# A change to a kernel

A Trainium2 kernel in raw Bass. Each change is traced through the code before it is run; then its result is given, and at the end why.

## The inputs

From the reference program:

~~~python
D_MODEL = 1024
BATCH = 1
SEQ = 128
DEPTH = 2
DEC_BATCH = 1
DEC_SEQ = 512
PAST_LEN = 128
GRID_W = 64
N_MIXERS = 2
N_ATTN_LAYERS = (DEPTH + 1) // 2
N_SSM_LAYERS = DEPTH // 2
N_HEADS = 16
N_KV_HEADS = 4
HEAD_DIM = 64
Q_WIDTH = N_HEADS * HEAD_DIM
KV_WIDTH = N_KV_HEADS * HEAD_DIM
WINDOW = 128
BLOCK = 128
ROPE_BASE = 10000.0
SSM_WIDTH = D_MODEL
SSM_GROUP = 16
N_GROUPS = SSM_WIDTH // SSM_GROUP
STATE = 64
SSM_CHUNK = 128
D_FF = -(-8 * D_MODEL // (3 * 256)) * 256
DN_ALPHA = (2 * DEPTH) ** 0.25
DN_BETA = (8 * DEPTH) ** -0.25
LN_EPS = 1e-5
NEG_INF = -1e30
kernel_name = "hybrid_swa_s5_diffusion_step"
~~~

The reference program's inputs, by name, type and shape:

~~~text
x_prompt: float32 [1, 128, 1024]
x_sample: float32 [1, 512, 1024]
cache_k: float32 [1, 1, 128, 4, 64]
cache_v: float32 [1, 1, 128, 4, 64]
state_ssm_re: float32 [1, 1, 2, 64, 64]
state_ssm_im: float32 [1, 1, 2, 64, 64]
c: float32 [1, 1024]
c_ctx: float32 [1024]
w_ada: float32 [2, 1024, 6144]
b_ada: float32 [2, 6144]
ln_g: float32 [2, 2, 1024]
ln_b: float32 [2, 2, 1024]
w_qkv: float32 [1, 1024, 1536]
w_o: float32 [1, 1024, 1024]
attn_sink: float32 [1, 16]
ssm_w_in: float32 [1, 1024, 1024]
ssm_lam_re: float32 [1, 2, 64, 64]
ssm_lam_im: float32 [1, 2, 64, 64]
ssm_log_dt: float32 [1, 2, 64]
ssm_b_re: float32 [1, 2, 64, 64, 16]
ssm_b_im: float32 [1, 2, 64, 64, 16]
ssm_c_re: float32 [1, 2, 64, 16, 64]
ssm_c_im: float32 [1, 2, 64, 16, 64]
ssm_d: float32 [1, 1024]
ssm_w_glu: float32 [1, 1024, 2048]
ssm_w_out: float32 [1, 1024, 1024]
ffn_w1: float32 [2, 1024, 2816]
ffn_w3: float32 [2, 1024, 2816]
ffn_w2: float32 [2, 2816, 1024]
~~~

## The kernel

This version passes the check below. Parts that the changes do not touch are left out, as marked.

~~~python
from contextlib import ExitStack, nullcontext
import numpy as np
import concourse.bass as bass
from concourse import mybir
ACT = mybir.ActivationFunctionType
ALU = mybir.AluOpType
F32 = mybir.dt.float32
F32R = mybir.dt.float32r
P = 128
D = 1024
KT = D // P
CTX = 128
LAT = 512
TOK = CTX + LAT
HALF = TOK // 2
FF = 2816
HEADS = 16
KV_HEADS = 4
HD = 64
GROUPS = 64
GCH = 16
STATE = 64
CHUNK = 8
NCHUNK = TOK // CHUNK
CCH = CTX // CHUNK
LCH = LAT // CHUNK
ALPHA = 4.0 ** 0.25
LN_EPS = 1e-5
SCALE = HD ** -0.5
NEG = -1e30
# ... lines 31 to 36 left out
for _ph, (_f0, _n) in enumerate(PHASES):
    STAGES += [(f"up0{_ph}", 2 * _n), (f"down0{_ph}", 8)]
STAGES += [("win", 8), ("glu", 16), ("wout", 8)]
for _ph, (_f0, _n) in enumerate(PHASES):
    STAGES += [(f"up1{_ph}", 2 * _n), (f"down1{_ph}", 8)]
BASE, COUNT = {}, {}
_at = 0
for _name, _n in STAGES:
    BASE[_name], COUNT[_name] = _at, _n
    _at += _n
PANELS = _at
ADA = 2 * MODQ
ADA_FIRST, ADA_SECOND = 2 * KT, MODQ + 2 * KT
ADA_SECOND_AT, ADA_THIRD_AT = BASE["wo"] + SLOTS, BASE["glu"] + SLOTS
def ada_before(name):
    return ADA_FIRST if name == "qkv" else ADA_SECOND if BASE[name] < BASE["glu"] else ADA
PAIRS_BEFORE, _at = {}, 0
for _name, _n in STAGES:
    PAIRS_BEFORE[_name] = _at
    if _name.startswith("up") or _name == "glu":
# ... lines 57 to 69 stand in the diff
    ang = np.stack([(t // 64).astype(np.float32)[:, None] * inv, (t % 64).astype(np.float32)[:, None] * inv])
    rope = np.zeros((2, P, LAT), np.float32)
    for p in range(P):
        axis, half, f = (p % HD) // 32, (p % 32) // 16, p % 16
        rope[0, p] = np.cos(ang[axis, :, f])
        rope[1, p] = np.sin(ang[axis, :, f]) * (1.0 if half else -1.0)
    return {"k_ident": ident, "k_masks": masks, "k_rope": rope}
class Chain:
    def __init__(self, eng, sem):
        self.eng, self.sem, self.n, self.i, self.per = eng, sem, 0, None, 0
    def value(self):
        return self.n if self.i is None else self.n + self.i * self.per
    def link(self, ins):
        self.n += 1
        ins.then_inc(self.sem, 1)
# ... lines 85 to 90 left out
def hybrid_step(nc, I, O):
    ctx = ExitStack()
    with ctx:
        def psum(name, shape):
            return ctx.enter_context(nc.psum_tensor(name, shape, F32))
        def sem(name):
            return ctx.enter_context(nc.semaphore(name))
        top = [((nc.sbuf_base + 63) // 64) * 64]
        def place(name, shape, dt=F32, at=None):
            size = int(np.prod(shape[1:])) * 4
            size = (size + 31) // 32 * 32
            where = top[0] if at is None else at
            t = nc.alloc_sbuf_tensor_at(name, shape, dt, offset=where)
            if at is None:
                top[0] += size
            return t, where + size
        def sb(name, shape, dt=F32):
            return place(name, shape, dt)[0]
        X = sb("X", [P, KT, TOK])
# ... lines 110 to 122 left out
        XH = sb("XH", [P, KT, TOK], F32R)
        XL = sb("XL", [P, KT, TOK], F32R)
        AR, AI = sb("AR", [P, 2, GROUPS]), sb("AI", [P, 2, GROUPS])
        H0, FINS = sb("H0", [P, 2, GROUPS]), sb("FINS", [P, 2, GROUPS])
        common_end = top[0]
        HH, e = place("HH", [P, KT, TOK], F32R, at=common_end)
        HL, e = place("HL", [P, KT, TOK], F32R, at=e)
        GT, e = place("GT", [P, 2, TOK], at=e)
        HT, ffn_end = place("HT", [P, 2, TOK], at=e)
        ACC, _e = place("ACC", [P, TOK], at=nc.sbuf_usable_end // 32 * 32 - 4 * TOK)
        SQ, e = place("SQ", [P, 2, TOK], at=common_end)
        YT, e = place("YT", [P, 2, TOK], at=e)
        XM, e = place("XM", [P, 2, TOK], at=e)
        RSTD, e = place("RSTD", [P, TOK], at=e)
        RT, e = place("RT", [P, TOK], at=e)
        STD, ln_end = place("STD", [P, TOK], at=e)
# ... lines 139 to 152 stand in the diff
        CV, e = place("CV", [P, 2 * P], at=e)
        SINK, e = place("SINK", [P, HEADS], at=e)
        STAT, e = place("STAT", [P, 8, 8], at=e)
        xh_at = common_end - 4 * 512 - 2 * KT * TOK * 4
        G, e = place("G", [P, 2, 2, 8, 9, GCH], at=xh_at)
        BTS, e = place("BTS", [P, 2, 8, 2, P], at=e)
        BBS, e = place("BBS", [P, 2, 2, 8, GCH], at=e)
        assert e <= common_end - 4 * 512
        Q1, e = place("Q1", [P, 8, 6, GCH], at=e)
        assert e <= common_end - 4 * 512
        acc_at = nc.sbuf_usable_end // 32 * 32 - 4 * TOK
        early = acc_at - 4 * (4 * GROUPS * GCH) - 4 * (4 * STATE + 8 * P + 12 * STATE + 8 + D)
        assert early >= ffn_end
        LAM, e = place("LAM", [GROUPS, 2, 2, STATE], at=early)
        ZR, e = place("ZR", [GROUPS, P], at=e)
# ... lines 168 to 197 left out
        ST, st_end = place("ST", [P, TOK // CHUNK + 2, 2, GROUPS], at=common_end + 4 * KT * TOK)
        UT, _e = place("UT", [P, KT, TOK], at=common_end + 4 * KT * TOK)
        YC, e = place("YC", [NCHUNK, 2, CHUNK, P], at=common_end + 4 * KT * TOK)
        YIN, e = place("YIN", [P, KT, TOK], at=e)
# ... lines 202 to 213 left out
        U_SCR = nc.dram_tensor("u_scratch", (D, TOK), F32, kind="Internal").ap()
        OUTN, _e = place("OUTN", [P, 2, D], at=common_end)
        assert e <= nc.sbuf_usable_end, (e, nc.sbuf_usable_end)
        PS = psum("PS", [P, 8, 512])
        PSF = PS[:, :, :].rearrange("p b n -> p (b n)")
        def halves(bank):
            return PS[:, bank:bank + 2, 0:HALF]
# ... lines 221 to 236 left out
        attn_in = sem("attn_in")
# ... lines 238 to 245 left out
        mt_in = sem("mt_in")
        mods_ps = sem("mods_ps")
        mods_read = sem("mods_read")
        ada_done = sem("ada_done")
        x_t = sem("x_t")
        x_ready = sem("x_ready")
        xm_ready = sem("xm_ready")
        xh_ready = sem("xh_ready")
        xl_ready = sem("xl_ready")
        ln_sum, ln_mean, ln_cent = sem("ln_sum"), sem("ln_mean"), sem("ln_cent")
        ln_sq, ln_sqsum, ln_std = sem("ln_sq"), sem("ln_sqsum"), sem("ln_std")
        ln_y, ln_x = sem("ln_y"), sem("ln_x")
        out_t, out_a, out_v = sem("out_t"), sem("out_a"), sem("out_v")
        out_dma = [sem(f"out_dma{u}") for u in range(2)]
        kv_out = sem("kv_out")
# ... lines 261 to 267 stand in the diff
             "in", "a", "v", "t", "g", "kern_ps", "ks_copied", "ks", "bp", "bpv", "bt_ps", "bt",
             "inc_ps", "inc_a", "inc_v", "scan_t", "scan", "ent_a", "ent_v", "y_ps", "y", "yt_ps",
             "fin_ps", "fin", "fin_out", "gelu", "gelu_hi", "gelu_lo")]
        cp_out, bt_out, ks_out = [[sem(f"s5_{x}_out{u}") for u in range(2)] for x in ("cp", "bt", "ks")]
        u_out, u_in = [[sem(f"s5_u_{x}{half}") for half in range(2)] for x in ("out", "in")]
        bt_in = [sem(f"s5_bt_in{u}") for u in range(2)]
        cp_in = [sem(f"s5_cp_in{u}") for u in range(2)]
        pchain = Chain(nc.gpsimd, pool_chain)
        def loop(eng, trips):
            return eng.Fori(0, trips) if trips > 1 else nullcontext(0)
        def panel_parts(name, i, u):
            full = RAW[:, u, :, :]
            if name == "qkv":
                w = I["w_qkv"][0].rearrange("(k p) n -> p k n", p=P)
                if isinstance(i, int) and i == 2:
                    return [(full, w[:, :, D + P * u:D + P * u + P])]
                return [(RAW[:, u, :, HD * h:HD * h + HD], w[:, :, bass.ds(512 * i + 256 * h + HD * u, HD)])
                        for h in range(2)]
            if name == "wo":
                w = I["w_o"][0].rearrange("(b h j d) n -> b h d j n", b=2, h=2, j=4)
                return [(RAW[HD * h:HD * h + HD, u, 4 * b:4 * b + 4, :], w[b, h][:, :, bass.ds(512 * i + P * u, P)])
                        for b in range(2) for h in range(2)]
            if name.startswith("up"):
                layer, ph = int(name[2]), int(name[3])
                w = I["ffn_w1" if u % 2 == 0 else "ffn_w3"][layer].rearrange("(k p) n -> p k n", p=P)
                return [(full, w[:, :, bass.ds(PHASES[ph][0] * P + 256 * i + P * (u // 2), P)])]
            if name.startswith("down"):
                layer, ph = int(name[4]), int(name[5])
                f0, n = PHASES[ph]
                w = I["ffn_w2"][layer].rearrange("(k p) n -> p k n", p=P)
                return [(RAW[:, u, 0:n, :], w[:, f0:f0 + n, bass.ds(512 * i + P * u, P)])]
            if name == "glu":
                w = I["ssm_w_glu"][0].rearrange("(k p) (v c n) -> p k v c n", p=P, v=2, n=P)
                src = w[:, :, 1 - u % 2, bass.ds(2 * i + u // 2, 1), :]
                return [(full, src.rearrange("p k a n -> p k (a n)"))]
            w = I["ssm_w_in" if name == "win" else "ssm_w_out"][0].rearrange("(k p) n -> p k n", p=P)
            return [(full, w[:, :, bass.ds(512 * i + P * u, P)])]
        def load_turn(sp, name, i, first=False, after_ada=0):
            for u in range(SLOTS):
# ... lines 307 to 309 left out
                elif not first:
# ... lines 311 to 318 left out
        def load_ada(sp, first, count, dense=None):
            layer, col = divmod(first, MODQ)
            w = I["w_ada"][layer].rearrange("(u k p) n -> u p k n", p=P, u=SLOTS)
            def body(i, peeled=False):
                for u in range(SLOTS):
                    if not peeled:
                        sp.wait_ge(ada_done, first + SLOTS * i + u - SLOTS + 1)
# ... lines 326 to 331 left out
            if dense is None:
# ... lines 333 to 338 left out
        def split_hi(n, u, ada, first=False):
            nc.scalar.wait_ge(raw_in[u], (n - u) * 16 + 64 + ada * 16)
            if not first:
                nc.scalar.wait_ge(pe_done, n - SLOTS + 1)
            nc.scalar.activation(WH[:, u], RAW[:, u], ACT.Copy).then_inc(hi_ready, 1)
        def split_lo(n, u):
            nc.vector.wait_ge(hi_ready, n + 1)
            nc.vector.tensor_tensor(WL[:, u], RAW[:, u], WH[:, u].bitcast(F32), ALU.subtract).then_inc(lo_ready, 1)
# ... lines 347 to 355 left out
        def pe_stage(pe, name, moving_h, moving_l, kt=KT, ready=None, count=0):
            base = BASE[name]
            def tile(u, k):
                for w, m, start, stop in ((WH, moving_h, k == 0, False), (WH, moving_l, False, False),
                                          (WL, moving_h, False, k == kt - 1)):
# ... lines 361 to 371 left out
            for k in range(kt):
                pe.wait_ge(ready, count + k + 1)
                for u in range(SLOTS):
                    ins = tile(u, k)
                    if k == kt - 1:
                        ins.then_inc(pe_done, 1)
            with loop(pe, COUNT[name] // SLOTS - 1) as i:
                for u in range(SLOTS):
                    split_panel(base + SLOTS * (i + 1) + u)
                    for k in range(kt):
                        ins = tile(u, k)
                    ins.then_inc(pe_done, 1)
        def pe_ada(pe, group, bank):
# ... lines 385 to 388 left out
            for k in range(2):
                for u in range(SLOTS):
                    if k == 0:
                        pe.wait_ge(raw_in[u], 64 * (group + 1) + 16 * before)
                    ins = nc.tensor.matmul(PS[QUAD * u:QUAD * u + QUAD, bank, :], SC[:, 2 * u + k, :],
# ... lines 394 to 397 left out
        ADA_PARTS = [(0, 0, 2, 3, 0), (0, 2, 6, 7, 0), (1, 0, 2, 7, P), (1, 2, 6, 7, 0)]
        GROUPS_IN = [4, 12, 16, 24]
        def act_rows(group, bank):
# ... lines 401 to 406 left out
            a.activation(ROWS[:, :], PS[:, bank, :], ACT.Copy).then_inc(rows_read, 1)
        def pool_ada(part):
            g = nc.gpsimd
            layer, first, end, bank, c0 = ADA_PARTS[part]
# ... lines 411 to 418 left out
            n = (end - first) * KT
            for s in range(2):
                for u in range(SLOTS):
                    row = (2 * u + s) * n
                    g.dma_start(MT[row % P:row % P + n, part % 2, row // P], M_SCR[layer, s, u].rearrange("(q p) -> q p", p=P)
                                [first * KT:end * KT, :]).then_inc(mt_in, 16)
# ... lines 425 to 437 left out
        def pe_mods(pe, part):
            layer, first, end, bank, c0 = ADA_PARTS[part]
            n = 2 * (end - first) * KT
# ... lines 441 to 443 left out
            for half, c in folds:
                ins = nc.tensor.matmul(PS[:, bank, c0:c0 + n], MT[:, part % 2, half, :], IDENT[:, c:c + n],
                                       start=((half, c) == folds[0]), stop=((half, c) == folds[-1]))
            ins.then_inc(mods_ps, 1)
        def pe_ffn(pe, layer, r):
            for ph, (_first, n) in enumerate(PHASES):
                up, down = f"up{layer}{ph}", f"down{layer}{ph}"
                pe_stage(pe, up, XH, XL, ready=xl_ready, count=r * KT)
# ... lines 452 to 465 left out
        v_link = vchain.link
        def act_gated(name, func):
            base = BASE[name]
            def body(i, last):
                for c in range(2):
# ... lines 471 to 477 left out
                    nc.scalar.activation(HH[:, bass.ds(2 * i + c, 1), :].rearrange("p a t -> p (a t)"),
                                         HT[:, c, :], ACT.Copy).then_inc(hid_hi, 1)
            stage_loop(nc.scalar, name, body)
        def dve_gated(name, pairs_before):
            base = BASE[name]
            def body(i, last):
                for c in range(2):
                    n = base + SLOTS * i + 2 * c
                    pair = pairs_before + 2 * i + c
                    nc.vector.wait_ge(silu_done, pair + 1)
                    nc.vector.wait_ge(pe_done, n + 2)
                    if pairs_before:
                        nc.vector.wait_ge(hid_lo, pair - 1)
# ... lines 491 to 495 left out
                    nc.vector.wait_ge(hid_hi, pair + 1)
                    one = bass.ds(2 * i + c, 1)
                    nc.vector.tensor_tensor(HL[:, one, :].rearrange("p a t -> p (a t)"), HT[:, c, :],
                                            HH[:, one, :].rearrange("p a t -> p (a t)").bitcast(F32),
                                            ALU.subtract).then_inc(hid_lo, 1)
# ... lines 501 to 508 left out
        def stream_parts(permuted):
            if not permuted:
                return [(0, 0, slice(0, CTX), slice(0, CTX)), (1, 0, slice(CTX, HALF), slice(CTX, HALF)),
                        (1, 1, slice(0, HALF), slice(HALF, TOK))]
            return [(s, h, cs, h) for h in range(2) for s, cs in ((0, slice(0, CCH)), (1, slice(CCH, NCHUNK)))]
        norm_after = [BASE["wo"] + 8, BASE["down02"] + 8, BASE["wout"] + 8, BASE["down12"] + 8]
        def dve_residual(name, layer, gate):
# ... lines 516 to 522 left out
            def body(i, last):
                for u in range(SLOTS):
# ... lines 525 to 528 left out
                    for s, b, cols, where in stream_parts(layer == 1):
                        if layer == 0:
                            src, dst = PS[:, 2 * u + b, cols], tile[:, where]
# ... lines 532 to 537 left out
                    if sums:
                        k = SLOTS * i + u
                        if k:
                            v_link(add_to_sum(k - 1))
# ... lines 542 to 562 left out
        def dve_mods(part):
            v = nc.vector
            layer, first, end, bank, c0 = ADA_PARTS[part]
            q = slice(first * KT, end * KT)
            n = (end - first) * KT
            if part:
                v.wait_ge(mods_ps, max(part, 2))
                src = PS[:, bank, c0:c0 + 2 * n].rearrange("p (s q) -> p q s", s=2)
# ... lines 571 to 577 left out
            for sixth in range(first, end):
                cols = MODS[:, layer, sixth * KT:(sixth + 1) * KT, :]
                if sixth % 3 == 1:
                    v_link(v.tensor_scalar(cols, cols, 1.0, None, ALU.add))
                if sixth % 3 == 2:
                    v_link(v.tensor_scalar(cols, cols, 1.0 / ALPHA, None, ALU.mult))
        def perm_view(tile):
            return tile.rearrange("p (t c) -> p t c", c=NCHUNK)
        def dve_norm(q):
            v = nc.vector
            v.wait_ge(ln_mean, q + 1)
            for k in range(KT):
                v.tensor_tensor(by_half(X[:, k, :]), by_half(X[:, k, :]), halves(0), ALU.subtract).then_inc(ln_cent, 1)
            v.wait_ge(ln_std, 2 * q + 2)
            v_link(v.tensor_tensor(RT[:, :], RSTD[:, :], RSTD[:, :], ALU.mult))
            v_link(v.scalar_tensor_tensor(out=by_half(RT[:, :]), in0=halves(2), scalar=LN_EPS / ALPHA ** 2,
                                          in1=by_half(RT[:, :]), op0=ALU.add, op1=ALU.mult))
            v_link(v.tensor_scalar(RT[:, :], RT[:, :], -0.5, 1.5, ALU.mult, ALU.add))
            v_link(v.tensor_tensor(RSTD[:, :], RSTD[:, :], RT[:, :], ALU.mult))
# ... lines 597 to 623 left out
        def dve_modulate(r, layer, shift, before):
            v = nc.vector
            def low(k):
                v.wait_ge(xh_ready, KT * r + k + 1)
                v.tensor_tensor(XL[:, k, :], XM[:, k % 2, :], XH[:, k, :].bitcast(F32), ALU.subtract).then_inc(xl_ready, 1)
            for k in range(KT):
# ... lines 630 to 634 left out
                for s in range(2):
                    if r < 2:
                        cols = slice(0, CTX) if s == 0 else slice(CTX, TOK)
                        src, dst = X[:, k, cols], XM[:, k % 2, cols]
                    else:
                        cols = slice(0, CCH) if s == 0 else slice(CCH, NCHUNK)
# ... lines 641 to 647 left out
        def act_high(r, k):
            a = nc.scalar
            a.wait_ge(xm_ready, KT * r + k + 1)
            a.activation(XH[:, k, :], XM[:, k % 2, :], ACT.Copy).then_inc(xh_ready, 1)
        def dve_norm_modulate(q, r, layer, shift):
            dve_norm(q)
            def before(k):
                if k == 0:
                    dve_norm_scale(q, 0)
                if k < KT - 1:
                    dve_norm_scale(q, k + 1)
                nc.vector.wait_ge(ln_x, KT * q + k + 1)
            dve_modulate(r, layer, shift, before)
        def act_norm_modulate(q, r):
            act_norm(q)
            act_norm_shift(q, 0)
            for k in range(KT):
                if k < KT - 1:
# ... lines 666 to 676 stand in the diff
            t = lambda bank, col, src: nc.tensor.transpose(PS[:, bank, P * col:P * col + P], src, IDENT[:, :])
            for bank in range(2):
                for b in range(2):
                    for d in range(2):
                        c0 = CTX + P * (2 * bank + b)
                        ins = t(bank, 2 * b + d, QKVT[:, 10 + d, c0:c0 + P])
                ins.then_inc(att_t, 1)
            for d in range(2):
                t(2, d, QKVT[:, 10 + d, 0:CTX])
                ins = t(2, 2 + d, QKVT[:, 8 + d, 0:CTX])
            ins.then_inc(att_t, 1)
            for d in range(2):
                ins = t(3, d, CK[:, P * d:P * d + P])
            ins.then_inc(att_t, 1)
        def act_attention_start():
# ... lines 692 to 698 stand in the diff
            a.activation(KN[:, :], PS[:, 2, 2 * P:4 * P], ACT.Copy).then_inc(att_kv, 1)
            a.wait_ge(att_t, 4)
            a.activation(KCT[:, :, :].rearrange("p b d -> p (b d)"), PS[:, 3, 0:2 * P], ACT.Copy).then_inc(att_kv, 1)
        SWAP_HALVES = [(p + 16) % 32 for p in range(32)]
        def dve_rotate(out, src, cos, sin, swap):
            v = nc.vector
            v_link(v.stream_shuffle(swap, src, SWAP_HALVES))
            v_link(v.tensor_tensor(swap, swap, sin, ALU.mult))
            v_link(v.tensor_tensor(out, src, cos, ALU.mult))
            return v.tensor_tensor(out, out, swap, ALU.add)
        def dve_attention_start():
            v = nc.vector
            v.wait_ge(psum_free, qkv_end)
            v.wait_ge(attn_in, 16 * ATTN_DMAS)
# ... lines 713 to 732 stand in the diff
            sin = ROPE[:, 1, tok].unsqueeze(1).to_broadcast([P, 4, P])
            if turn >= 4:
                v.wait_ge(att_s, 8 * (turn - 2) + 8)
# ... lines 736 to 758 stand in the diff
            v_link(v.reciprocal(STAT[:, 7, c:c + 4], STAT[:, 6, c:c + 4]))
            for j in range(4):
# ... lines 761 to 771 stand in the diff
                dve_normalize(t)
                if t + 1 < len(STEPS):
                    dve_mask(t + 1)
                if t < 2:
                    dve_keys(t)
                if t + 2 < len(STEPS) and t % 2 == 0 and STEPS[t + 2][0] is not None:
                    dve_queries(t + 2)
                if t:
# ... lines 780 to 786 stand in the diff
            for j in range(4):
                a.activation(S[:, c + j, 0:width], S[:, c + j, 0:width], ACT.Exp, bias=STAT[:, 2, c + j:c + j + 1],
                             scale=SCALE, accum_out=STAT[:, 4, c + j:c + j + 1]).then_inc(att_exp, 1)
# ... lines 790 to 829 stand in the diff
                for j in range(4):
                    pe.wait_ge(att_p, 4 * t + j + 1)
                    if 4 * t + j >= 2:
                        pe.wait_ge(att_pt, 4 * t + j - 1)
                    for k in range(kt):
                        ins = nc.tensor.transpose(PS[:, 4 + j % 2, P * k:P * k + P],
                                                  S[:, 4 * (t % 2) + j, P * k:P * k + P], IDENT[:, :])
                    ins.then_inc(att_tr, 1)
                if t in ADA_STEPS:
                    pe_ada(pe, GROUPS_IN[0] + ADA_STEPS.index(t), 7)
# ... lines 840 to 850 stand in the diff
        def complex_mult(eng, chn, out_re, out_im, ar, ai, br, bi, t1, t2, minus_bi=None):
            chn.link(eng.tensor_tensor(t1, ar, br, ALU.mult))
            chn.link(eng.tensor_tensor(t2, ai, bi, ALU.mult))
            chn.link(eng.tensor_tensor(out_re, t1, t2, ALU.subtract))
            chn.link(eng.tensor_tensor(t1, ar, bi if minus_bi is None else minus_bi, ALU.mult))
            chn.link(eng.tensor_tensor(t2, ai, br, ALU.mult))
            return eng.tensor_tensor(out_im, t1, t2, ALU.add if minus_bi is None else ALU.subtract)
        def pool_ssm_start(g):
            g.wait_ge(att_ol, len(STEPS))
            by_group = lambda a: a.rearrange("d g p -> g d p")
            g.dma_start(LAM[:, 0], by_group(I["ssm_lam_re"][0])).then_inc(ssm_in, 16)
            g.dma_start(LAM[:, 1], by_group(I["ssm_lam_im"][0])).then_inc(ssm_in, 16)
            g.dma_start(GM[:, 4], by_group(I["state_ssm_re"][0, 0])).then_inc(ssm_in, 16)
            g.dma_start(GM[:, 5], by_group(I["state_ssm_im"][0, 0])).then_inc(ssm_in, 16)
            for d in range(2):
                g.dma_start(LDT[:, d:d + 1], I["ssm_log_dt"][0, d].rearrange("(g a) -> g a", a=1)).then_inc(ssm_in, 16)
            for r, nm in enumerate(("re", "im")):
                for d in range(2):
                    rows = slice(STATE * d, STATE * d + STATE)
                    g.dma_start(BN[rows, r], I["ssm_b_" + nm][0, d].rearrange("g p m -> p g m")).then_inc(ssm_in, 16)
                    g.dma_start(CN[:, r, :, d, :], I["ssm_c_" + nm][0, d].rearrange("g n p -> (g n) p")
                                 .rearrange("(T q) p -> q T p", q=P)).then_inc(ssm_in, 16)
            g.dma_start(DB[:, :], I["ssm_d"][0:1, :].to_broadcast([GCH, D])).then_inc(ssm_in, 16)
# ... lines 874 to 884 left out
        def act_ssm_start():
            a = nc.scalar
            a.wait_ge(ssm_t, 1)
            a.activation(AC[:, :, :], PS[:, 0, 0:6 * GROUPS].rearrange("p (a g) -> p a g", g=GROUPS), ACT.Copy).then_inc(ssm_a, 1)
            for n in range(4):
                a.wait_ge(ssm_t, 2 + n)
                a.activation(CT[:, n // 2, 4 * (n % 2):4 * (n % 2) + 4, :].rearrange("p a n -> p (a n)"),
                             PS[:, 4 + n, :], ACT.Copy).then_inc(ssm_a, 1)
            a.wait_ge(ssm_v, 4)
            a.activation(POWB[0:64], POW[0:64, :, 0:8, :][:, :, ::-1, :], ACT.Copy).then_inc(ssm_a, 1)
            a.activation(POWB[64:P], POW[64:P, :, 0:8, :], ACT.Copy).then_inc(ssm_a, 1)
            a.activation(POWC[0:64, 0:2], POW[0:64], ACT.Copy).then_inc(ssm_a, 1)
            a.activation(POWC[0:64, 2], POW[0:64, 1], ACT.Copy, scale=-1.0).then_inc(ssm_a, 1)
            a.activation(POWC[64:P, 0:2], POW[64:P][:, :, ::-1, :], ACT.Copy).then_inc(ssm_a, 1)
            a.activation(POWC[64:P, 2], POW[64:P, 1][:, ::-1, :], ACT.Copy, scale=-1.0).then_inc(ssm_a, 1)
        def dve_discretise():
# ... lines 901 to 909 left out
            chn.link(ts(T1[:, :], ZI[:, :], 1.0 / (2 * np.pi), None, ALU.mult))
# ... lines 911 to 933 left out
            chn.link(tt(gm(3), gm(3), T3[:, :], ALU.subtract))
# ... lines 935 to 986 left out
        def dve_kernels(T, slot):
# ... lines 988 to 990 left out
            v_link(v.tensor_tensor(mid, mid, KM[:, slot], ALU.add))
            v.tensor_tensor(mid, mid, DI[:, bass.ds(8 * T, 8), :], ALU.add).then_inc(ks_ready, 1)
        def dve_prep(i, slot, first):
# ... lines 994 to 999 left out
            if not first:
# ... lines 1001 to 1005 left out
            if not first:
                v.wait_ge(bt_ps, 4 * T - 4)
            v.wait_ge(g_ready, 2 * T + 2)
            complex_mult(v, vchain, *inputs_powers(T, slot, slice(POOL_GROUPS, 8), w(W1, 8, 2), w(W2, 8, 2))).then_inc(bpv_ready, 1)
            v.wait_ge(bpv_ready, T + 1)
            if not first or slot:
                dve_kernels(T - 1, 1 - slot)
        def pool_prep(T):
# ... lines 1014 to 1017 left out
            complex_mult(g, pchain, *inputs_powers(T, T % 2, slice(0, POOL_GROUPS), Q1[:, :, :, :], Q2[:, :, :, :])).then_inc(bp_ready, 1)
# ... lines 1019 to 1022 left out
        def act_prep(i, slot, first):
# ... lines 1024 to 1026 left out
            for d in range(2):
                rows = slice(64 * d, 64 * d + 64)
                a.dma_start(C_SCR[bass.ds(T, 1)][:, rows].rearrange("a p (g n) -> p (a g) n", n=P),
                            G[rows, slot, :, :, 1 - d:9 - d, :].rearrange("p r g k n -> p (r g) (k n)")).then_inc(cp_out[slot], 16)
            a.wait_ge(kern_ps, 16 * T + 16)
            if not first:
                a.wait_ge(ks_out[slot], 16 * i)
            bwd, fwd = [PS[0:GCH, b:b + 2, :].rearrange("m b (g n) -> m (b g) n", n=P) for b in (4, 6)]
            a.activation(KS[:, slot, :, 0:7 * GCH], bwd[:, :, 0:7 * GCH], ACT.Copy).then_inc(ks_copied, 1)
            a.activation(KS[:, slot, :, 7 * GCH:15 * GCH], fwd, ACT.Copy).then_inc(ks_copied, 1)
            a.activation(KM[:, slot], bwd[:, :, 7 * GCH:P], ACT.Copy).then_inc(ks_copied, 1)
            if not first:
                a.wait_ge(bt_out[slot], 16 * i)
            for n in range(4):
                a.wait_ge(bt_ps, 4 * T + n + 1)
                a.activation(BTS[:, slot, 2 * n:2 * n + 2, :, :].rearrange("p g r n -> p (g r n)"), PS[:, n, :], ACT.Copy).then_inc(bt_ready, 1)
# ... lines 1043 to 1045 left out
            if not first or slot:
                store_kernels(T - 1, 1 - slot)
        def pe_prep(i, slot, first):
# ... lines 1049 to 1051 left out
            if not first or slot:
                pe.wait_ge(ks_copied, 3 * T)
            for g in range(8):
                for d in range(2):
                    rows = FWD if d else BWD
                    for r in range(2):
                        c0 = P * (g % 4)
                        ins = nc.tensor.matmul(PS[0:GCH, 4 + 2 * d + g // 4, c0:c0 + P], BBS[rows, slot, r, g, :],
                                               G[rows, slot, r, g, 1 - d:9 - d, :].rearrange("p k n -> p (k n)"),
# ... lines 1061 to 1064 left out
            if not first or slot:
# ... lines 1066 to 1071 left out
        def over_batches(eng, body, chn=None, per=0):
            for slot in range(2):
                body(0, slot, True)
            with eng.Fori(1, NB // 2) as i:
                if chn is not None:
# ... lines 1077 to 1079 left out
                if chn is not None:
                    chn.leave(NB // 2 - 1)
        def scan_views():
            return [(FWD, slice(0, CCH), slice(1, 1 + CCH)), (FWD, slice(CCH, NCHUNK), slice(CCH + 2, CCH + 2 + LCH)),
                    (BWD, slice(0, CCH), slice(CCH, 0, -1)), (BWD, slice(CCH, NCHUNK), slice(CCH + 1 + LCH, CCH + 1, -1))]
        def entering_views():
            return [(FWD, slice(0, CCH), slice(0, CCH)), (FWD, slice(CCH, NCHUNK), slice(CCH + 1, CCH + 1 + LCH)),
                    (BWD, slice(0, CCH), slice(CCH - 1, None, -1)), (BWD, slice(CCH, NCHUNK), slice(CCH + LCH, CCH, -1))]
        def load_u8(eng, half):
            eng.wait_ge(u_out[half], 16 * 4)
            gs = slice(32 * half, 32 * half + 32)
# ... lines 1091 to 1093 left out
        def pool_ssm(g):
# ... lines 1095 to 1109 left out
            for r, nm in enumerate(("new_re", "new_im")):
# ... lines 1111 to 1120 left out
        def pe_ssm(pe):
            pe.wait_ge(psum_free, BASE["win"] + KT)
            for T in range(NB):
# ... lines 1124 to 1128 left out
                for g in range(8):
                    for r in range(2):
                        c0 = 256 * (g % 2) + P * r
                        ins = nc.tensor.matmul(PS[:, 4 * (T % 2) + g // 2, c0:c0 + NCHUNK], BT[:, T % 2, g, r, :],
# ... lines 1133 to 1166 left out
        def scan_inputs(engine, T, parts, done):
            engine.wait_ge(inc_ps, T + 1)
            for rows, chunks, slots in parts:
                src = PS[rows, 4 * (T % 2):4 * (T % 2) + 4, :].rearrange("p b (g r c) -> p (b g) r c", g=2, r=2)[:, :, :, chunks]
                dst = ST[rows, slots, :, 8 * T:8 * T + 8].rearrange("p c r g -> p g r c")
                if engine is nc.scalar:
                    ins = engine.activation(dst, src, ACT.Copy)
# ... lines 1174 to 1176 left out
        def entering(engine, T, parts, done):
            for rows, chunks, slots in parts:
                src = ST[rows, slots, :, 8 * T:8 * T + 8].rearrange("p c r g -> p r g c")
                dst = ENT[rows, :, 8 * T:8 * T + 8, chunks]
                if engine is nc.scalar:
                    ins = engine.activation(dst, src, ACT.Copy)
# ... lines 1183 to 1185 left out
        def act_ssm():
# ... lines 1187 to 1197 left out
            for T in range(NB + 1):
                if T < NB:
# ... lines 1200 to 1202 left out
                    a.activation(YC[:, T % 2].rearrange("c t (g n) -> c g t n", n=GCH),
                                 PSF[0:NCHUNK, 1024 * (T % 2):1024 * (T % 2) + 1024].rearrange("c (g t n) -> c g t n", g=8, n=GCH),
                                 ACT.Copy).then_inc(y_ready, 1)
# ... lines 1206 to 1209 left out
            a.activation(FIN[:, :, :].rearrange("g r n -> g (r n)"), PS[0:GROUPS, 0, 0:2 * P], ACT.Copy).then_inc(fin_ready, 1)
            a.wait_ge(y_ps, NB)
            for m in range(KT):
                a.wait_ge(gelu_done, m + 1)
                a.activation(XH[:, m, :], YIN[:, m, :], ACT.Copy).then_inc(gelu_hi, 1)
        def dve_ssm():
# ... lines 1216 to 1218 left out
            v_link(v.memset(ST[:, 0, :, :], 0.0))
            v_link(v.tensor_copy(ST[:, CCH + 1, :, :], H0[:, :, :]))
# ... lines 1221 to 1225 left out
            def run(trips, first, n, count0):
                with loop(v, trips) as i:
                    for u in range(UN):
                        c = count0 + 4 * UN * i + 4 * u
                        s = first + UN * i + u
# ... lines 1231 to 1254 left out
            for m in range(KT):
                v.wait_ge(gelu_hi, m + 1)
                v.tensor_tensor(XL[:, m, :], YIN[:, m, :], XH[:, m, :].bitcast(F32), ALU.subtract).then_inc(gelu_lo, 1)
        def XBANK(k):
            return 4 + 2 * (k % 2)
        def act_out(a):
            for b in range(5):
# ... lines 1262 to 1264 left out
                a.activation(OUTN[:, b % 2, 0:512], PS[:, 2 * (b % 4), :], ACT.Copy).then_inc(out_a, 1)
# ... lines 1266 to 1282 left out
        block = ctx.enter_context(nc.Block())
        @block.sync
        def _(sp):
            rows = [(0, 0, I["b_ada"].rearrange("l (q p) -> (l q) p", p=P)),
                    (0, 96, I["ln_g"].rearrange("l i (k p) -> (l i k) p", p=P)),
                    (1, 0, I["ln_b"].rearrange("l i (k p) -> (l i k) p", p=P)),
                    (1, 32, I["c_ctx"].rearrange("(k p) -> k p", p=P)),
                    (1, 40, I["c"].rearrange("b (k p) -> (b k) p", p=P)),
                    (1, 48, I["ssm_d"].rearrange("b (k p) -> (b k) p", p=P))]
            for t, r, src in rows:
                sp.dma_start(SV[r:r + src.shape[0], t, :], src).then_inc(small_in, 16)
            sp.dma_start(IDENT[:, :], I["k_ident"]).then_inc(const_in, 16)
# ... lines 1295 to 1306 left out
                    load_outputs_matrices(sp)
                    for i in range(1, COUNT[name] // SLOTS):
                        load_turn(sp, name, i, after_ada=ADA if i == 1 else 0)
                else:
                    load_stage(sp, name)
            for b in range(5):
                sp.wait_ge(out_a, b + 1)
                sp.wait_ge(out_v, b + 1)
                dst = O["y_prompt"][0] if b == 0 else O["y_sample"][0][P * (b - 1):P * b, :]
                sp.dma_start(dst, OUTN[:, b % 2, :]).then_inc(out_dma[b % 2], 16)
            sp.wait_ge(out_dma[0], 48)
            sp.wait_ge(out_dma[1], 32)
            sp.wait_ge(kv_out, 32)
        @block.scalar
        def _(a):
# ... lines 1322 to 1329 stand in the diff
            a.dma_start(CV[:, :], I["cache_v"][0, 0].rearrange("s h d -> s (h d)")).then_inc(attn_in, 16)
            a.dma_start(SINK[:, :], I["attn_sink"][0:1, :].to_broadcast([P, HEADS])).then_inc(sink_in, 16)
            a.wait_ge(sv_t, 1)
            a.activation(PV1[:, :], PS[:, 0, 0:P], ACT.Copy).then_inc(pv_ready, 1)
            a.activation(PV2[:, :], PS[:, 1, 0:56], ACT.Copy).then_inc(pv_ready, 1)
            a.wait_ge(pv_ready, 2)
            a.wait_ge(memset_done, 3)
            a.activation(SC[:, :, 0:2].rearrange("p k s -> p s k"), PV2[:, 32:48].rearrange("p (s k) -> p s k", s=2), ACT.Silu).then_inc(silu_c, 1)
            for k in range(KT):
                a.wait_ge(x_t, k + 1)
                a.activation(X[:, k, :], PSF[:, XBANK(k) * 512:XBANK(k) * 512 + TOK], ACT.Copy).then_inc(x_ready, 1)
            for group in range(GROUPS_IN[0]):
                act_rows(group, 3)
            for u in range(SLOTS):
                split_hi(u, u, first=True, ada=ADA_FIRST)
# ... lines 1345 to 1374 left out
        @block.vector
        def _(v):
# ... lines 1377 to 1387 left out
            dve_store("qkv", QKVT)
# ... lines 1389 to 1422 left out
        @block.gpsimd
        def _(g):
            g.wait_ge(att_kv, 4)
            g.dma_start(O["new_k"][0, 0].rearrange("s h d -> s (h d)"), KN[:, :]).then_inc(kv_out, 16)
            g.dma_start(O["new_v"][0, 0].rearrange("s h d -> s (h d)"), VN[:, 0, :]).then_inc(kv_out, 16)
# ... lines 1428 to 1437 left out
        @block.tensor
        def _(pe):
# ... lines 1440 to 1455 left out
            pe_stage(pe, "qkv", XH, XL, ready=xl_ready)
# ... lines 1457 to 1461 left out
            pe.wait_ge(att_ol, len(STEPS))
            pe_stage(pe, "wo", XH, XL, ready=xl_ready)
# ... lines 1464 to 1470 left out
            pe_stage(pe, "win", XH, XL, ready=xl_ready, count=2 * KT)
            pe_ssm(pe)
            pe_stage(pe, "glu", XH, XL, ready=gelu_lo)
# ... lines 1474 to 1478 left out
OUTPUTS = {"y_prompt": (1, CTX, D), "y_sample": (1, LAT, D), "new_k": (1, 1, CTX, KV_HEADS, HD),
           "new_v": (1, 1, CTX, KV_HEADS, HD), "new_re": (1, 1, 2, GROUPS, STATE), "new_im": (1, 1, 2, GROUPS, STATE)}
def kernel(**inputs):
# ... lines 1482 to 1484 left out
    arrays = {n: np.ascontiguousarray(a) for n, a in inputs.items()}
# ... lines 1486 to 1492 left out
~~~

## The check

Each version is built for the chip and then run in the instruction-level simulator with its race detector on. The run must end, and the outputs must be finite and agree with the reference within bounds. A version can fail by a data race, a semaphore race, a deadlock, NaN or inf, wrong values, a read of memory that it has not written, or a refusal by the build. The simulator fills memory that was never written with NaN and refuses most reads of bytes that still belong to an earlier tile.

## Change 1, to the kernel above

~~~diff
--- before.py
+++ after.py
@@ -57,13 +57,12 @@
         _at += _n // 2
 def host_constants():
     ident = np.eye(P, dtype=np.float32)
-    masks = np.zeros((4, P, 4 * P), np.float32)
+    masks = np.zeros((P, 7 * P), np.float32)
     q = np.arange(P)[:, None]
     k = np.arange(P)[None, :]
-    masks[:, :, P:2 * P] = np.where(k >= q, 0.0, NEG)
-    masks[:, :, 3 * P:] = np.where(k <= q, 0.0, NEG)
-    masks[0, :, P:2 * P] = NEG
-    masks[3, :, 3 * P:] = NEG
+    masks[:, P:2 * P] = np.where(k >= q, 0.0, NEG)
+    masks[:, 3 * P:4 * P] = np.where(k <= q, 0.0, NEG)
+    masks[:, 6 * P:] = np.where(k <= q, 0.0, NEG)
     t = np.arange(LAT)
     nf = HD // 4
     inv = np.power(np.float32(10000.0), -np.arange(nf, dtype=np.float32) / np.float32(nf)).astype(np.float32)
@@ -139,14 +138,14 @@
         XN, e = place("XN", [P, 5, D], at=ln_end)
         SV, e = place("SV", [P, 2, P], at=e)
         QKVT, e = place("QKVT", [P, 12, TOK], at=common_end)
-        VN, e = place("VN", [P, 7, 2 * P], at=e)
-        KR, e = place("KR", [P, 2, LAT + 2 * P], at=e)
+        VN, e = place("VN", [P, 5, 2 * P], at=e)
+        KR, e = place("KR", [P, 2, LAT], at=e)
         KCT, e = place("KCT", [P, 2, P], at=e)
         QR, e = place("QR", [P, 2, 4, P], at=e)
         S, e = place("S", [P, 8, 4 * P], at=e)
         PT, e = place("PT", [P, 4, 4, P], at=e)
         KN, _e = place("KN", [P, 2 * P], at=e - 4 * 2 * P)
-        MASK, e = place("MASK", [P, 4, 4 * P], at=e)
+        MASK, e = place("MASK", [P, 7 * P], at=e)
         ROPE, e = place("ROPE", [P, 2, LAT], at=e)
         SWAP, e = place("SWAP", [P, LAT], at=e)
         CK, e = place("CK", [P, 2 * P], at=e)
@@ -261,7 +260,7 @@
         (att_t, att_kv, att_qrot, att_s, att_max, att_stat, att_exp, att_p, att_tr, att_pt,
          att_pv, att_oh, att_ol) = [sem("att_" + x) for x in (
              "t", "kv", "qrot", "s", "max", "stat", "exp", "p", "tr", "pt", "pv", "oh", "ol")]
-        ATTN_DMAS = 8
+        ATTN_DMAS = 5
         (ssm_in, ssm_a, ssm_v, ssm_t, g_ready, kern_ps, ks_copied, ks_ready, bp_ready, bpv_ready, bt_ps, bt_ready,
          inc_ps, inc_a, inc_v, scan_t, scan_done, ent_a, ent_v, y_ps, y_ready, yt_ps, fin_ps,
          fin_ready, fin_out, gelu_done, gelu_hi, gelu_lo) = [sem("s5_" + x) for x in (
@@ -666,11 +665,14 @@
                     act_norm_shift(q, k + 1)
                 act_high(r, k)
         qkv_end = BASE["wo"]
-        STEPS = [(block, B, h) for block in (None, 0, 1, 2, 3) for B in range(2) for h in range(2)]
-        ADA_STEPS = [0, 1, 2, 3] + list(range(4, 20, 2))
+        STEPS = [(block, B, pair) for block in (None, 0, 1, 2, 3) for B in range(2) for pair in range(2)]
+        HEADS_OF = [(j, h) for j in range(2) for h in range(2)]
+        ADA_STEPS = list(range(4, 16))
         assert len(ADA_STEPS) == GROUPS_IN[2] - GROUPS_IN[0]
         def key_tiles(block):
-            return 1 if block is None else 4
+            return 1 if block is None else 4 if block in (1, 2) else 3
+        def first_key(block):
+            return max(block - 1, 0)
         def pe_attention_start(pe):
             pe.wait_ge(psum_free, qkv_end)
             pe.wait_ge(attn_in, 16 * ATTN_DMAS)
@@ -692,7 +694,7 @@
             a = nc.scalar
             for bank in range(2):
                 a.wait_ge(att_t, bank + 1)
-                a.activation(VN[:, 2 + 2 * bank:4 + 2 * bank, :].rearrange("p b d -> p (b d)"), PS[:, bank, :],
+                a.activation(VN[:, 1 + 2 * bank:3 + 2 * bank, :].rearrange("p b d -> p (b d)"), PS[:, bank, :],
                              ACT.Copy).then_inc(att_kv, 1)
             a.wait_ge(att_t, 3)
             a.activation(VN[:, 0, :], PS[:, 2, 0:2 * P], ACT.Copy).then_inc(att_kv, 1)
@@ -713,20 +715,22 @@
             v.wait_ge(sink_in, 16)
         def dve_keys(B):
             v = nc.vector
-            v_link(v.memset(VN[:, 1 + 5 * B, :], 0.0))
-            v_link(v.memset(KR[:, B, 0:P], 0.0))
-            v_link(v.memset(KR[:, B, P + LAT:], 0.0))
-            v_link(dve_rotate(KR[:, B, P:P + LAT], QKVT[:, 8 + B, CTX:TOK], ROPE[:, 0, :], ROPE[:, 1, :], SWAP[:, :]))
+            v_link(dve_rotate(KR[:, B, :], QKVT[:, 8 + B, CTX:TOK], ROPE[:, 0, :], ROPE[:, 1, :], SWAP[:, :]))
         def queries(block, B):
             first = 0 if block is None else block * P + CTX
             return QKVT[:, 4 * B:4 * B + 4, bass.ds(first, P)]
-        def attended(T, block, B, rows):
+        def attended(T, block, B, pair):
             first = 0 if block is None else block * P + CTX
-            return T[rows, 4 * B:4 * B + 4, first:first + P]
-        def pv_out(h):
-            return PS[HD * h:HD * h + HD, 6, :].rearrange("p (j q) -> p j q", j=4)
+            return T[:, 4 * B + 2 * pair:4 * B + 2 * pair + 2, first:first + P]
+        def pv_out(t):
+            return PS[:, 6, 2 * P * (t % 2):2 * P * (t % 2) + 2 * P]
+        def by_head(row):
+            return row.rearrange("p (j h) -> p j h", h=2)
+        def mask(block):
+            first = 4 * P if block == 0 else 0
+            return MASK[:, first:first + P * key_tiles(block)]
         def dve_queries(t):
-            block, B, h = STEPS[t]
+            block, B, pair = STEPS[t]
             v, turn = nc.vector, t // 2
             tok = slice(block * P, block * P + P)
             cos = ROPE[:, 0, tok].unsqueeze(1).to_broadcast([P, 4, P])
@@ -736,23 +740,23 @@
             dve_rotate(QR[:, turn % 2, :, :], queries(block, B), cos, sin,
                        SWAP[:, :].rearrange("p (a t) -> p a t", a=4)).then_inc(att_qrot, 1)
         def dve_mask(t):
-            block, B, h = STEPS[t]
+            block, B, pair = STEPS[t]
             v, width, c = nc.vector, P * key_tiles(block), 4 * (t % 2)
             if t >= 2:
                 v.wait_ge(att_tr, 4 * (t - 2) + 4)
             for j in range(4):
                 v.wait_ge(att_s, 4 * t + j + 1)
-                v.tensor_tensor_reduce(out=S[:, c + j, 0:width], in0=PS[:, j, 0:width], in1=MASK[:, block or 0, 0:width],
+                v.tensor_tensor_reduce(out=S[:, c + j, 0:width], in0=PS[:, j, 0:width], in1=mask(block),
                                        scale=1.0, scalar=-3.0e38, op0=ALU.add, op1=ALU.max,
                                        accum_out=STAT[:, 0, c + j:c + j + 1]).then_inc(att_max, 1)
             v.wait_ge(att_max, 4 * t + 4)
-            row = lambda r: STAT[:, r, c:c + 4]
-            sink = SINK[:, 8 * B + 4 * h:8 * B + 4 * h + 4]
+            row = lambda r: by_head(STAT[:, r, c:c + 4])
+            sink = SINK[:, 8 * B:8 * B + 8].rearrange("p (h j) -> p j h", h=2)[:, 2 * pair:2 * pair + 2, :]
             v_link(v.scalar_tensor_tensor(out=row(1), in0=row(0), scalar=SCALE, in1=sink, op0=ALU.mult, op1=ALU.max))
             v_link(v.tensor_scalar(row(2), row(1), -1.0, None, ALU.mult))
             v.tensor_tensor(row(3), sink, row(1), ALU.subtract).then_inc(att_stat, 1)
         def dve_normalize(t):
-            block, B, h = STEPS[t]
+            block, B, pair = STEPS[t]
             v, width, c = nc.vector, P * key_tiles(block), 4 * (t % 2)
             v.wait_ge(att_exp, 5 * t + 5)
             v_link(v.tensor_tensor(STAT[:, 6, c:c + 4], STAT[:, 4, c:c + 4], STAT[:, 5, c:c + 4], ALU.add))
@@ -761,11 +765,10 @@
                 v.tensor_scalar(S[:, c + j, 0:width], S[:, c + j, 0:width], STAT[:, 7, c + j:c + j + 1], None,
                                 ALU.mult).then_inc(att_p, 1)
         def dve_attended(t):
-            block, B, h = STEPS[t]
-            rows = slice(HD * h, HD * h + HD)
+            block, B, pair = STEPS[t]
             nc.vector.wait_ge(att_oh, t + 1)
-            nc.vector.tensor_tensor(attended(XL, block, B, rows), pv_out(h), attended(XH, block, B, rows).bitcast(F32),
-                                    ALU.subtract).then_inc(att_ol, 1)
+            nc.vector.tensor_tensor(attended(XL, block, B, pair), pv_out(t).rearrange("p (j q) -> p j q", j=2),
+                                    attended(XH, block, B, pair).bitcast(F32), ALU.subtract).then_inc(att_ol, 1)
         def dve_attention():
             dve_mask(0)
             for t in range(len(STEPS)):
@@ -780,7 +783,7 @@
                     dve_attended(t - 1)
             dve_attended(len(STEPS) - 1)
         def act_exp(t):
-            block, B, h = STEPS[t]
+            block, B, pair = STEPS[t]
             a, width, c = nc.scalar, P * key_tiles(block), 4 * (t % 2)
             a.wait_ge(att_stat, t + 1)
             a.activation(STAT[:, 5, c:c + 4], STAT[:, 3, c:c + 4], ACT.Exp).then_inc(att_exp, 1)
@@ -790,40 +793,46 @@
         def act_attention():
             a = nc.scalar
             act_exp(0)
-            for t, (block, B, h) in enumerate(STEPS):
+            for t, (block, B, pair) in enumerate(STEPS):
                 kt = key_tiles(block)
                 if t:
                     a.wait_ge(att_pv, t)
                 if t == 4:
                     a.wait_ge(kv_out, 32)
-                for j in range(4):
-                    a.wait_ge(att_tr, 4 * t + j + 1)
-                    a.activation(PT[:, 0:kt, j, :], PS[:, 4 + j % 2, 0:P * kt].rearrange("p (k q) -> p k q", k=kt),
+                for i, (j, h) in enumerate(HEADS_OF):
+                    a.wait_ge(att_tr, 4 * t + i + 1)
+                    a.activation(PT[:, 0:kt, 2 * h + j, :], PS[:, 4 + i % 2, 0:P * kt].rearrange("p (k q) -> p k q", k=kt),
                                  ACT.Copy).then_inc(att_pt, 1)
                 if t + 1 < len(STEPS):
                     act_exp(t + 1)
                 if t in ADA_STEPS:
                     act_rows(GROUPS_IN[0] + ADA_STEPS.index(t), 7)
                 a.wait_ge(att_pv, t + 1)
-                a.activation(attended(XH, block, B, slice(HD * h, HD * h + HD)), pv_out(h), ACT.Copy).then_inc(att_oh, 1)
+                a.activation(attended(XH, block, B, pair), pv_out(t).rearrange("p (j q) -> p j q", j=2), ACT.Copy).then_inc(att_oh, 1)
         def pe_scores(pe, t):
-            block, B, h = STEPS[t]
-            rows = slice(HD * h, HD * h + HD)
-            if h == 0 and block is not None:
+            block, B, pair = STEPS[t]
+            kt = key_tiles(block)
+            if pair == 0 and block is not None:
                 pe.wait_ge(att_qrot, 2 * block + B + 1)
-            for j in range(4):
-                if t:
-                    pe.wait_ge(att_max, 4 * (t - 1) + j + 1)
-                keys = QKVT[rows, 8 + B, 0:CTX] if block is None else KCT[rows, B, :]
-                ins = nc.tensor.matmul(PS[:, j, 0:P], queries(block, B)[rows, j, :], keys, start=True, stop=True)
-                if block is not None:
-                    ins = nc.tensor.matmul(PS[:, j, P:4 * P], QR[rows, (t // 2) % 2, j, :],
-                                           KR[rows, B, P * block:P * block + 3 * P], start=True, stop=True)
-                ins.then_inc(att_s, 1)
+            for j in range(2):
+                for h in range(2):
+                    if t:
+                        pe.wait_ge(att_max, 4 * (t - 1) + 2 * j + h + 1)
+                    rows = slice(HD * h, HD * h + HD)
+                    keys = QKVT[rows, 8 + B, 0:CTX] if block is None else KCT[rows, B, :]
+                    ins = nc.tensor.matmul(PS[:, 2 * j + h, 0:P], queries(block, B)[rows, 2 * pair + j, :], keys,
+                                           start=True, stop=True)
+                    if block is None:
+                        ins.then_inc(att_s, 1)
+                for h in range(2 if block is not None else 0):
+                    rows = slice(HD * h, HD * h + HD)
+                    first = P * first_key(block)
+                    nc.tensor.matmul(PS[:, 2 * j + h, P:P * kt], QR[rows, (t // 2) % 2, 2 * pair + j, :],
+                                     KR[rows, B, first:first + P * (kt - 1)], start=True, stop=True).then_inc(att_s, 1)
         def pe_attention(pe):
             pe.wait_ge(att_kv, 5)
             pe_scores(pe, 0)
-            for t, (block, B, h) in enumerate(STEPS):
+            for t, (block, B, pair) in enumerate(STEPS):
                 if t + 1 < len(STEPS):
                     pe_scores(pe, t + 1)
                 kt = key_tiles(block)
@@ -840,11 +849,13 @@
                 pe.wait_ge(att_pt, 4 * t + 4)
                 if t >= 2:
                     pe.wait_ge(att_ol, t - 1)
-                c0 = P * B + HD * h
                 for k in range(kt):
-                    val = VN[:, 0, :] if block is None else CV[:, :] if k == 0 else VN[:, block + k, :]
-                    ins = nc.tensor.matmul(PS[HD * h:HD * h + HD, 6, :], val[:, c0:c0 + HD],
-                                           PT[:, k, :, :].rearrange("p j q -> p (j q)"), start=(k == 0), stop=(k == kt - 1))
+                    val = VN[:, 0, :] if block is None else CV[:, :] if k == 0 else VN[:, first_key(block) + k, :]
+                    for h in range(2):
+                        c0 = P * B + HD * h
+                        ins = nc.tensor.matmul(pv_out(t)[HD * h:HD * h + HD], val[:, c0:c0 + HD],
+                                               PT[:, k, 2 * h:2 * h + 2, :].rearrange("p j q -> p (j q)"),
+                                               start=(k == 0), stop=(k == kt - 1))
                 ins.then_inc(att_pv, 1)
         NB = GROUPS // 8
         FWD, BWD = slice(0, STATE), slice(STATE, P)
@@ -1322,8 +1333,7 @@
             for b in range(5):
                 src = I["x_prompt"][0] if b == 0 else I["x_sample"][0][P * (b - 1):P * b, :]
                 a.dma_start(XN[:, b, :], src).then_inc(x_in, 16)
-            for n in range(4):
-                a.dma_start(MASK[:, n, :], I["k_masks"][n]).then_inc(attn_in, 16)
+            a.dma_start(MASK[:, :], I["k_masks"]).then_inc(attn_in, 16)
             a.dma_start(ROPE[:, 0, :], I["k_rope"][0]).then_inc(attn_in, 16)
             a.dma_start(ROPE[:, 1, :], I["k_rope"][1]).then_inc(attn_in, 16)
             a.dma_start(CK[:, :], I["cache_k"][0, 0].rearrange("s h d -> s (h d)")).then_inc(attn_in, 16)
~~~

### Trace

1. The diff, hunk by hunk.
   - `host_constants`: `masks` becomes [128, 896].
   - Placement: VN has 5 rows, KR is [P,2,512], MASK is [P,896].
   - `ATTN_DMAS` goes from 8 to 5.
   - STEPS become (block, B, pair); HEADS_OF is new; ADA_STEPS are 4..15; `key_tiles` gives 1, 3 or 4; `first_key` is new.
   - `act_attention_start`: VN index base 1.
   - `dve_keys`: the memsets of padding go. `attended` covers 128 partitions, two tiles. `pv_out(t)` takes bank 6, all partitions, columns 256*(t%2) on. `by_head` and `mask` are new.
   - `dve_mask`: mask slice and SINK view.
   - `dve_attended`, `act_exp`, `act_attention`: pairs; PT index `2 * h + j`.
   - `pe_scores`: heads interleave over banks 2j+h.
   - `pe_attention`: PV runs both h per key tile.
   - Scalar block: one mask DMA.

2. Masks and keys. Block 0 has kt=3 and takes columns 512..895: zeros, zeros, `k <= q`. Its tiles are cache, block 0, block 1. Block 1 has kt=4 and columns 0..511: zeros, `k >= q`, zeros, `k <= q`, against cache, 0, 1, 2. Block 3 has kt=3, columns 0..383: cache, block 2 with `k >= q`, block 3. A None block takes 128 zeros. KR columns start at 128*first_key and run kt-1 tiles: 0..255, 0..383, 128..511, 256..511. All are in 512, and every column is written by the one rotate, so the removed memsets leave no unwritten byte.

3. Values. VN[1..2] comes from bank 0 and VN[3..4] from bank 1. For block 3, k=1 gives VN[3], which is latent block 2; k=2 gives VN[4]. For block 0, k=1,2 give VN[1], VN[2]. Row 0 holds the context. Five rows suffice.

4. DMA count. Mask 1, rope 2, CK 1, CV 1 makes 5, and the waits are 16*5. SINK has its own semaphore. This closes.

5. Layout. Relative to common_end, XN and SV end at 44544. New: QKVT to 30720, VN to 35840, KR to 39936, KCT to 40960, QR to 45056, S to 61440, PT to 69632, MASK to 73216. The early-loaded MASK starts above 44544. KN is the last 1024 bytes of PT, which is PT[:,3,2:4]; at t<4 kt is 1, and at t==4 ACT waits `kv_out` 32. Space shrinks.

6. Scores. Could interleaved row tiles share a bank? h=0 (rows 0-63) writes bank 2j and h=1 writes bank 2j+1, for both the cache part and the window part, so a bank sees one row tile per step. Reuse waits `4 * (t - 1) + 2 * j + h + 1`, the mask reduction that read that same bank. For t=4, j=1, h=1 the value is 16, bank 3 of step 3. `att_s` counts 4t+2j+h+1 in that order, with the increment on the window matmul. The second `start=True` in a bank clears bits, not data, and nothing accumulates there. Closed.

7. Head order. STAT column c+2j+h; SINK view `(h j) -> p j h` sliced at 2*pair gives head 8B+4h+2pair+j, the same head as QKVT tile 4B+2pair+j, rows h. PT slot 2h+j is filled from the i-th transpose with (j,h) of HEADS_OF, so `2 * h:2 * h + 2` is 256 contiguous columns. `attended` puts h on partitions and j on tiles. Consistent.

8. ADA_STEPS has 12 entries, equal to 16-4. Both PE and ACT use the same list and the same index. Apart from the printed `raw_in` wait of `pe_ada`, the waits inside `pe_ada` and `act_rows` are in left-out lines.

9. PV flags. Groups h=0 (quadrants 0-1) and h=1 (quadrants 2-3) interleave in bank 6. The Trainium skill's PSUM page says a first matmul clears the bank on the quadrants it writes, so neither clears the other. Step t+1's start clears bits in step t's columns, but step t's group has already issued all its matmuls. Values survive.

10. Bank 6 between engines: does anything order PE's PV of step t against the reads of step t-1? Formerly `pv_out(h)` put adjacent steps in different partition halves. Now every step uses all four quadrants, and only columns alternate: step 5 uses 256..511, step 4 uses 0..255. The PE wait remains `if t >= 2: pe.wait_ge(att_ol, t - 1)`. `dve_attended(t)` takes `att_ol` to t+1, so t-1 covers steps up to t-2 only. At t=5 the wait is 4, which is steps 0..3; step 4's read is not covered.

11. Is step 4's read ordered by another chain? The ACT read is: its `att_oh` activation of step 4 precedes step 5's PT copies on ACT's FIFO, and PE waits `att_pt` 24. The DVE read is not. In `dve_attention` at t=5 the order is `dve_normalize(5)`, `dve_mask(6)`, then `dve_attended(4)`. PE's PV(5) needs PT(5), hence transposes(5), hence `att_p` from `dve_normalize(5)`. `pe_scores(6)`, issued before it, needs `att_max` of step 5, also earlier. Nothing PE waits for lies after `dve_mask(6)`. So after normalize(5), PE/ACT transpose, copy and run PV(5) while DVE does four masked reductions and then reads PS[:,6,0:256]. Both touch bank 6 in the same quadrants with no order.

12. A second pair: ACT's read of `pv_out(5)` waits only `att_pv` 6, and DVE's `dve_attended(4)` can be running then. Two readers, one bank and quadrant. The PSUM page states that a TensorE write beside a VectorE read, and ScalarE with VectorE reads, collide on one bank × quadrant even at disjoint columns. The first trip, t=1, has no `att_ol` wait at all, so PV(1) against `dve_attended(0)` is open too; at t=19 the wait of 18 leaves step 18 open.

13. Weighing. Byte ranges never overlap: the same columns recur two steps later, behind `att_ol` t-1. Masks, keys, heads, counts and space close. What stands is the bank 6 sharing of PE's writes with DVE's reads, recurring on every step and ordered by no wait. Whether the run meets it depends on the detector treating a bank as the unit, which the check's words about race detection leave likely. The forecast is a PSUM bank conflict in bank 6; if it were not reported, the values should agree.

Verdict before the run: it fails with a data race (chance of passing: 30 in 100).

### Result

The version failed with a data race.

~~~text
PsumBankConflict: PSUM bank conflict (core 0): DVE READ(PS) and the earlier Activation READ(PS) both use PSUM bank 6, partitions 0-31, and nothing orders them: the earlier instruction is Activation instruction #80 and engine DVE is only synchronized with Activation instructions through #70.
Prior Instruction I-1324 : ACT Activation wait:S[att_pv]>=2 out=[dt.float32r@XH_63_set+1280:[[5120, 128], [640, 2], [1, 128]]] in=[dt.float32@PS_set+3328:[[4096, 128], [1, 256]], 0, 1, 0] func=ActivationFunctionType.Copy  update:S[att_oh]++1
Current Instruction I-3096 : DVE TensorTensor wait:S[att_oh]>=1 out=[dt.float32r@XL_64_set:[[5120, 128], [640, 2], [1, 128]]] in=[dt.float32@PS_set+3072:[[4096, 128], [1, 256]], dt.float32@XH_63_set:[[5120, 128], [640, 2], [1, 128]]] op=AluOpType.subtract  update:S[att_ol]++1
~~~

## Trying a fix

Step 12 found it: the ACT read at `PS_set+3328`, waiting `att_pv` >= 2, is `pv_out(1)`, and the DVE read at `PS_set+3072` is `dve_attended(0)`. Making PV of step t wait `att_ol` >= t also closes steps 10 and 11, and no bank is free.

~~~diff
--- before.py
+++ after.py
@@ -848,6 +848,6 @@
                     pe_ada(pe, GROUPS_IN[0] + ADA_STEPS.index(t), 7)
                 pe.wait_ge(att_pt, 4 * t + 4)
-                if t >= 2:
-                    pe.wait_ge(att_ol, t - 1)
+                if t:
+                    pe.wait_ge(att_ol, t)
                 for k in range(kt):
                     val = VN[:, 0, :] if block is None else CV[:, :] if k == 0 else VN[:, first_key(block) + k, :]
~~~

PV(t) now follows `dve_attended(t - 1)`, and ACT's read of step t follows PV(t), so bank 6 has one order: write, ACT read, DVE read. No cycle appears: before that DVE read stand `dve_normalize(t)` and `dve_mask(t + 1)`, and their transposes and scores are issued ahead of PV(t). The remaining risk is a hidden fault in the left-out lines, likely around the moved `ADA_STEPS` and bank 7; it weighs little. Chance of passing: 87 in 100.

The patched version passed the check.

The run confirms that waiting `att_ol` >= t before PV(t) clears the bank 6 conflict and that no second fault shows; it was not run on a chip. The patch cures the fault and keeps the whole change. It gives up the overlap of PV(t) with `dve_mask(t + 1)` and `dve_attended(t - 1)`. The alternating columns of `pv_out(t)` are no longer needed. The forecast's risk around `ADA_STEPS` was a guess at left-out lines and did not show.

## Why change 1 failed

The rule is the PSUM page's: two engines must not access one bank × quadrant at the same time, reads against reads and disjoint columns included. In the passing kernel `pv_out(h)` gave adjacent steps different partition halves, hence different quadrants, and `att_ol` at t-1 protected a half reused two steps later. The page measures `PSUM_COLLISION` and wrong read data when such accesses overlap, so the fault could show on a chip too; that was not run.

The trace in hindsight. Step 12 describes the reported pair of reads at steps 5 and 4, and the run met it at steps 1 and 0; steps 10 and 11 found the missing order behind it. Step 6's "with the increment on the window matmul" holds only from step 4 on: a None block has no window matmul, and its matmul against the context keys carries the increment. Step 12's "waits only `att_pv` 6" is right for the instruction itself, though ACT reaches it after `act_exp(6)` and its `att_stat` 7, which still precedes `dve_attended(4)`. Step 13's "recurring on every step" is false: step 0 has no earlier step, so it is steps 1 to 19. Step 11 leans on unseen lines of `pe_ada`. The result settles step 13's doubt whether a bank is the detector's unit. PE's write against DVE's read, which step 13 put first, is not the pair named; the patched version's `att_ol` wait orders it too.

To carry over. When PSUM regions used in turn move from separate partition quadrants to separate columns of one bank, check that a wait orders each engine's access against the other engines' accesses of the previous step, reads included.
